# A change to a kernel

A Trainium2 kernel in Tile for eight cores. Each change is traced through the code before it is run; then its result is given, and at the end why.

## The inputs

From the reference program:

~~~python
D_MODEL = 1024
BATCH = 1
SEQ = 1024
DEPTH = 1
GDN_HEADS = 4
GDN_DK = 128
GDN_DV = 128
GDN_CONV = 4
GDN_CHUNK = 64
NSA_HEADS = 8
NSA_KV_HEADS = 2
NSA_DH = 64
CMP_BLOCK = 32
CMP_STRIDE = 16
CMP_HIDDEN = 256
SEL_BLOCK = 64
SEL_TOPK = 16
SEL_Q_BLOCK = 64
WINDOW = 512
WIN_Q_BLOCK = 128
FORCE_SCORE = 1e9
D_FF = 2816
FFN_CONV = 3
DN_ALPHA = (2 * DEPTH) ** 0.25
DN_BETA = (8 * DEPTH) ** -0.25
LN_EPS = 1e-5
RMS_EPS = 1e-6
GDN_QK = GDN_HEADS * GDN_DK
GDN_VW = GDN_HEADS * GDN_DV
NSA_QW = NSA_HEADS * NSA_DH
NSA_KVW = NSA_KV_HEADS * NSA_DH
IN_SIZES = (GDN_QK, GDN_QK, GDN_VW, GDN_VW, GDN_HEADS, GDN_HEADS,
            NSA_QW, NSA_KVW, NSA_KVW, NSA_KVW, NSA_KVW, NSA_KVW, NSA_KVW, 3 * NSA_HEADS,
            2 * D_MODEL)
D_IN = sum(IN_SIZES)
IN_SPLIT = [int(v) for v in np.cumsum(IN_SIZES)[:-1]]
kernel_name = "hybrid_gdn_nsa_convffn_deepnorm"
~~~

The reference program's inputs, by name, type and shape, before any split over the cores:

~~~text
x: bfloat16 [1, 1024, 1024]
w_in: bfloat16 [1, 1024, 5408]
gdn_conv_w: bfloat16 [1, 4, 1536]
gdn_a_log: bfloat16 [1, 4]
gdn_dt_bias: bfloat16 [1, 4]
gdn_norm_w: bfloat16 [1, 128]
cmp_pos_k: bfloat16 [1, 32, 64]
cmp_w1_k: bfloat16 [1, 2048, 256]
cmp_w2_k: bfloat16 [1, 256, 64]
cmp_pos_v: bfloat16 [1, 32, 64]
cmp_w1_v: bfloat16 [1, 2048, 256]
cmp_w2_v: bfloat16 [1, 256, 64]
w_branch_gdn: bfloat16 [1, 512, 1024]
w_branch_nsa: bfloat16 [1, 512, 1024]
w_out: bfloat16 [1, 1024, 1024]
ln1_g: bfloat16 [1, 1024]
ln1_b: bfloat16 [1, 1024]
w_up: bfloat16 [1, 1024, 5632]
ffn_conv_w: bfloat16 [1, 3, 5632]
w_down: bfloat16 [1, 2816, 1024]
ln2_g: bfloat16 [1, 1024]
ln2_b: bfloat16 [1, 1024]
~~~

## The kernel

This version passes the check below. Parts that the changes do not touch are left out, as marked.

~~~python
import numpy as np
import ml_dtypes
import concourse.bass as bass
import concourse.tile as tile
from concourse import mybir
from concourse.libnrt import PhysicalAddress
from concourse.replica_groups import get_dma_mask_from_physical, logical_to_physical_core_id
BF = mybir.dt.bfloat16
F32 = mybir.dt.float32
AF = mybir.ActivationFunctionType
ALU = mybir.AluOpType
AX = mybir.AxisListType
GROUPS = [list(range(8))]
NEG = -1e30
ALPHA = 2.0 ** 0.25
FG = [(0, 6), (6, 6), (12, 5), (17, 5)]
def input_shard_spec():
    return {}
def _consts():
    i = np.arange(128)
    P, C = i[:, None], i[None, :]
    ident = (P == C).astype(np.float32)
    half = (P // 64) == (C // 64)
# ... lines 24 to 51 left out
    cb = np.ascontiguousarray(np.concatenate(cols, 1)).astype(ml_dtypes.bfloat16)
# ... lines 53 to 56 left out
    f["p0"] = np.repeat((i < 64).astype(np.float32)[:, None], 128, 1)
    f["p1"] = np.repeat((i >= 64).astype(np.float32)[:, None], 128, 1)
    f["mq"] = np.where((P <= C) & half, 0.0, NEG)
    f["ma"] = np.where((P < C) & half, 0.0, NEG)
    f["hm"] = np.stack([(i < 64), (i >= 64)], 1).astype(np.float32)
    f["mhalf"] = np.full((128, 16), -0.5)
# ... lines 63 to 69 left out
def kernel(tc, ins, outs, dbg=None):
    nc = tc.nc
    V, S, G, T = nc.vector, nc.scalar, nc.gpsimd, nc.tensor
    cb_np, cbo, cf_np, cfo = _consts()
    cb_d = nc.inline_tensor(cb_np)
# ... lines 75 to 77 left out
    with st:
        P = st.enter_context(tc.sbuf_pool(name="P", bufs=1))
        AR = st.enter_context(tc.sbuf_pool(name="AR", bufs=1))
        R = st.enter_context(tc.sbuf_pool(name="R", bufs=2))
        PA = st.enter_context(tc.psum_pool(name="PA", bufs=3))
        PN = st.enter_context(tc.psum_pool(name="PN", bufs=1))
        PB = st.enter_context(tc.psum_pool(name="PB", bufs=2))
        cur = [0]
        def arena(name, shape, dt, at=None):
            n = int(np.prod(shape[1:])) * (2 if dt == BF else 4)
            n = (n + 31) // 32 * 32
            if at is None:
                at = cur[0]
                cur[0] += n
            return AR.tile(shape, dt, name=name, offset=at)
        def pa(shape, dt=F32):
            return PA.tile(shape, dt, name="pa", tag="pa")
        def pn(shape, dt=F32):
            return PN.tile(shape, dt, name="pn", tag="pn")
        def pb(shape, dt=F32):
            return PB.tile(shape, dt, name="pb", tag="pb")
        pid_sp = nc.sync.partition_id()
        pid_v = nc.vector.partition_id()
        def col(off, size, mult, div=1):
            e = pid_sp if div == 1 else pid_sp // div
            return bass.ds(e * mult + off, size)
        NCB = cb_np.shape[1] - 128
        cb = P.tile([128, NCB], BF, name="cb")
        cf = P.tile([128, cf_np.shape[1]], F32, name="cf")
        idt = P.tile([128, 128], BF, name="idt")
        def CB(k):
            o, n = cbo[k]
            return cb[:, o - 128:o - 128 + n]
        def CF(k):
            o, n = cfo[k]
            return cf[:, o:o + n]
        ident = idt[:]
        wbr = arena("wbr", [128, 8, 1024], BF)
        wout = arena("wout", [128, 8, 1024], BF)
# ... lines 117 to 125 left out
        va = arena("va", [128, 2, 8, 65], BF)
# ... lines 127 to 129 left out
        wt = arena("wt", [128, 8, 840], BF)
        wmix = arena("wmix", [128, 8, 256], BF)
        xT = arena("xT", [128, 8, 1026], BF)
        xs_at = cur[0]
        xs = arena("xs", [128, 8, 1024], BF)
        w1 = arena("w1", [128, 2, 16, 256], BF, at=xs_at)
        cur[0] = max(cur[0], E0 + 49152)
        E_end = cur[0]
        win = ins["w_in"]
        def ld(dst, src, eng=None):
            (eng or nc.sync).dma_start(out=dst, in_=src)
        def lw(c0, n, sl, dst=None):
            d = (wt if dst is None else dst)
            ld(d[:, :, c0:c0 + n], win[0, :, sl].rearrange("(k p) c -> p k c", p=128))
        xr = ins["x"][0].rearrange("(b p) d -> p b d", p=128)
        nc.scalar.dma_start(out=idt[:], in_=cb_d[:, 0:128])
        for i in range(4):
            ld(xs[:, 2 * i:2 * i + 2, :], xr[:, 2 * i:2 * i + 2, :], nc.scalar if i == 1 else nc.sync)
        lw(128, 128, col(512, 128, 128, 2))
        lw(0, 128, col(0, 128, 128, 2))
        lw(320, 64, col(1024, 64, 64))
        lw(256, 64, col(1536, 64, 64))
        cwq = P.tile([128, 4], BF, name="cwq")
        cwk = P.tile([128, 4], BF, name="cwk")
        cwv = P.tile([128, 4], BF, name="cwv")
        cw = ins["gdn_conv_w"]
        ld(cwq[:], cw[0, :, col(0, 128, 128, 2)].rearrange("j c -> c j"))
        ld(cwk[:], cw[0, :, col(512, 128, 128, 2)].rearrange("j c -> c j"))
        ld(cwv[64:128, :], cw[0, :, col(1024, 64, 64)].rearrange("j c -> c j"))
        lw(704, 64, col(2952, 64, 64, 4))
        lw(768, 64, col(3208, 64, 64, 4))
        lw(832, 1, col(2048, 1, 1, 2))
        lw(833, 1, col(2052, 1, 1, 2))
        lw(834, 3, col(3336, 3, 3))
        sc2 = P.tile([128, 2], BF, name="sc2")
        ld(sc2[:, 0:1], ins["gdn_a_log"][0:1, col(0, 1, 1, 2)].broadcast_to([128, 1]))
        ld(sc2[:, 1:2], ins["gdn_dt_bias"][0:1, col(0, 1, 1, 2)].broadcast_to([128, 1]))
        nw = P.tile([64, 1], BF, name="nw")
        ld(nw[:], ins["gdn_norm_w"][0:1, bass.ds((pid_sp % 2) * 64, 64)].rearrange("o c -> c o"))
        ld(cf[:], cf_d[:, :])
        lw(384, 64, col(2056, 64, 64))
        lw(448, 64, col(2824, 64, 64, 4))
        lw(512, 64, col(3080, 64, 64, 4))
        lw(576, 64, col(2568, 64, 64, 4))
        lw(640, 64, col(2696, 64, 64, 4))
        ld(cb[:], cb_d[:, 128:])
        lw(0, 128, col(3360, 128, 128), wmix)
        lw(128, 128, col(4384, 128, 128), wmix)
        w2 = P.tile([128, 2, 2, 128], BF, name="w2")
        G.memset(w2[:], 0.0)
        pe = P.tile([128, 2, 16], BF, name="pe")
        for i, sfx in enumerate("kv"):
            for par in range(2):
                ld(pe[par * 64:par * 64 + 64, i, :], ins["cmp_pos_" + sfx][0].rearrange("(l t) d -> t d l", t=2)[par])
            ld(w2[:, i, :, 0:64], ins["cmp_w2_" + sfx][0].rearrange("(k p) d -> p k d", p=128))
        def sl(n, o=0):
            return slice(o + n * 512, o + (n + 1) * 512)
        V.memset(xT[:, :, 0:2], 0.0)
        for b in range(8):
            p = pa([128, 8, 128], BF)
# ... lines 190 to 196 left out
        for i, sfx in enumerate("kv"):
            ld(w1[:, i, :, :], ins["cmp_w1_" + sfx][0].rearrange("(l q) h -> q l h", q=128))
        frow = R.tile([66, 2, 128], BF, name="frow", tag="frow", bufs=1)
        ld(frow[:], ins["ffn_conv_w"][0].rearrange("j (t p) -> (j t) p", p=128).rearrange("(a q) p -> q a p", q=66))
        lrow = R.tile([8, 2, 128], BF, name="lrow", tag="lrow", bufs=1)
        ld(lrow[:, 0, :], ins["ln1_g"][0].rearrange("(t p) -> t p", p=128))
        ld(lrow[:, 1, :], ins["ln1_b"][0].rearrange("(t p) -> t p", p=128))
        for r in range(2):
            src = ins["w_branch_gdn" if r == 0 else "w_branch_nsa"][0].rearrange("(k p) c -> p k c", p=128)
            ld(wbr[:, r * 4:r * 4 + 4, :], src)
        ld(wout[:], ins["w_out"][0].rearrange("(k p) c -> p k c", p=128))
        wu = ins["w_up"][0].rearrange("(k p) c -> p k c", p=128)
        def ldup(g):
            t0, n = FG[g]
            for r in range(2):
                for h in range(2):
                    ld(wup[g][:, 4 * h:4 * h + 4, r, :],
                       wu[:, 4 * h:4 * h + 4, r * 2816 + t0 * 128:r * 2816 + (t0 + n) * 128])
        cwf = P.tile([128, 12], F32, name="cwf")
        V.memset(cwf[:], 0.0)
        V.tensor_copy(cwf[:, 0:4], cwq[:])
        V.tensor_copy(cwf[:, 4:8], cwk[:])
        V.tensor_copy(cwf[64:128, 8:12], cwv[64:128, :])
        nwf = P.tile([64, 1], F32, name="nwf")
        V.tensor_scalar(nwf[:], nw[:], 0.5, None, ALU.mult)
        scf = P.tile([128, 2], F32, name="scf")
# ... lines 223 to 225 left out
        g1_at = cur[0]
        diag = arena("diag", [128, 12, 128], BF)
        for i in range(12):
            V.tensor_scalar(diag[:, i, :], ident, cwf[:, i:i + 1], None, ALU.mult)
        kp_at = cur[0]
        kpT = arena("kpT", [128, 1028], BF)
        qpT = arena("qpT", [128, 1028], BF)
        vp_at = cur[0]
        vpT = arena("vpT", [128, 1028], BF)
        V.memset(kpT[:, 0:3], 0.0)
        V.memset(qpT[:, 0:3], 0.0)
# ... lines 237 to 241 left out
        ncur = [N0]
        def arn(name, shape, dt):
            n = int(np.prod(shape[1:])) * (2 if dt == BF else 4)
            at = ncur[0]
            ncur[0] += (n + 31) // 32 * 32
            return AR.tile(shape, dt, name=name, offset=at)
        def two(eng_v, dst, src):
            if eng_v:
                V.tensor_copy(dst, src)
            else:
                S.copy(dst, src)
        def f4(shape):
            return R.tile(shape, F32, name="f4", tag="f4", bufs=4)
        def bc(t, n, m=8):
            return t.unsqueeze(2).broadcast_to([128, m, n])
        def bc4(a):
            return a.unsqueeze(1).broadcast_to([128, 4, 128])
        def proj(w, c0, evac, m=128):
            for n in range(2):
                p = pa([128, 512])
                for k in range(8):
                    T.matmul(p[0:m, :], w[:, k, c0:c0 + m], xT[:, k, 2 + n * 512:2 + (n + 1) * 512],
                             start=(k == 0), stop=(k == 7))
                evac(n, p)
        def projb(w, c0, evac, m=128):
            p = pb([128, 1024])
            for n in range(2):
                for k in range(8):
                    T.matmul(p[0:m, sl(n)], w[:, k, c0:c0 + m], xT[:, k, 2 + n * 512:2 + (n + 1) * 512],
                             start=(k == 0), stop=(k == 7))
                    if k % 2:
                        if k == 7:
                            evac(n, p[:, sl(n)])
                        yield 0.53
        def a2a(snd, rcv):
            with tc.collective(replica_groups=GROUPS, shared_outs=[rcv], sems=1) as cc:
                (r_,) = cc.sems
                cc.remote_dma_broadcast_einops(rcv, snd, remote_sem=r_, rearrange="R p S c -> S p R c")
                cc.wait_inc(r_, 16, acquire=[rcv])
        def exchange(src_rows, snd, rcv):
            p = pa([64, 8, 128], BF)
            for b in range(8):
                T.transpose(p[:, b, :], src_rows[:, b, :], ident)
            V.tensor_copy(snd[:, 0:4, 2:130], p[:, 0:4, :])
            S.copy(snd[:, 4:8, 2:130], p[:, 4:8, :])
            V.tensor_copy(snd[:, 1:8, 0:2], p[:, 0:7, 126:128])
            a2a(snd[:], rcv[:])
        ma_at = E_end + 67712
        def main():
            proj(wt, 128, lambda n, p: two(n, kpT[:, sl(n, 3)], p[:]))
            proj(wt, 0, lambda n, p: two(n, qpT[:, sl(n, 3)], p[:]))
            def ev_zv(n, p):
                S.copy(vpT[64:128, sl(n, 3)], p[64:128, :])
                th = f4([64, 512])
                S.activation(th[:], p[0:64, :], AF.Tanh, scale=0.5)
                V.scalar_tensor_tensor(th[:], th[:], 1.0, p[0:64, :], ALU.add, ALU.mult)
                G.tensor_scalar(gsrc[0:64, n * 4:n * 4 + 4, 2, 2:130],
                                th[:].rearrange("p (s c) -> p s c", s=4), nwf[:], None, ALU.mult)
            kq_at = cur[0]
            kqr = [arena("kqr%d" % i, [128, 8, 128], BF) for i in range(2)]
            ss = arena("ss", [128, 2, 8], F32)
            rn = arena("rn", [128, 2, 8], F32)
            def conv(i):
                src, d0, r = (kpT, 4, kqr[0]) if i == 0 else (qpT, 0, kqr[1])
                for hf in range(2):
                    hs = slice(4 * hf, 4 * hf + 4)
                    p = pa([128, 4, 128])
                    for b in range(4):
                        for j in range(4):
                            o = (hf * 4 + b) * 128 + j
                            T.matmul(p[:, b, :], src[:, o:o + 128], diag[:, d0 + j, :], start=(j == 0), stop=(j == 3))
                    th = f4([128, 4, 128])
                    S.activation(th[:], p[:], AF.Tanh, scale=0.5)
                    V.scalar_tensor_tensor(r[:, hs, :], th[:], 1.0, p[:], ALU.add, ALU.mult)
                    S.activation(th[:], r[:, hs, :], AF.Square)
                    V.tensor_reduce(ss[:, i, hs], th[:], AX.X, ALU.add)
                V.tensor_scalar(ss[:, i, :], ss[:, i, :], 4e-6, None, ALU.add)
                G.tensor_tensor(rn[:, i, :], ss[:, i, :], CF("mhalf")[:, 0:8], ALU.pow)
                if i:
                    V.tensor_scalar(rn[:, 1, :], rn[:, 1, :], 128.0 ** -0.5, None, ALU.mult)
            conv(0)
            sm = arena("sm", [128, 8, 5], F32)
            for b3 in range(0, 8, 3):
                nb = min(3, 8 - b3)
                p = pa([128, nb, 133])
                for b in range(nb):
                    bb = b3 + b
                    for k in range(8):
                        T.matmul(p[:, b, :], xT[:, k, 2 + bb * 128:2 + (bb + 1) * 128], wt[:, k, 704:837],
                                 start=(k == 0), stop=(k == 7))
                V.tensor_copy(sm[:, b3:b3 + nb, :], p[:, :, 128:133])
                S.copy(va[:, 0, b3:b3 + nb, 0:64], p[:, :, 0:64])
                S.copy(va[:, 1, b3:b3 + nb, 0:64], p[:, :, 64:128])
            conv(1)
            nea = P.tile([128, 1], F32, name="nea")
# ... lines 337 to 350 left out
            proj(wt, 256, ev_zv)
# ... lines 352 to 368 left out
            kn = arena("kn", [128, 8, 128], BF)
            qn = arena("qn", [128, 8, 128], BF)
            kT_at = cur[0]
            kT = arena("kT", [128, 8, 2, 128], BF)
            kde = arena("kde", [128, 8, 2, 128], BF, at=kp_at)
            qd = arena("qd", [128, 8, 128], BF)
            kvb = arena("kvb", [128, 8, 192], BF)
            DT = []
            dt_at = cur[0]
            for i, (row, mk) in enumerate(((0, "mq"), (5, "ma"))):
                dst = (kn, qn)[i]
                V.tensor_tensor(dst[:], kqr[i][:], bc(rn[:, i, :], 128), ALU.mult)
                if i:
                    yield 1.0
                p = pa([128, 8, 128], BF)
                for b in range(8):
                    T.transpose(p[:, b, :], dst[:, b, :], ident)
                S.copy(kT[:, :, i, :], p[:])
# ... lines 387 to 398 left out
                yield 1.0
            pv = pa([128, 8, 64])
            for b in range(8):
                for j in range(4):
                    T.matmul(pv[:, b, :], vpT[:, b * 128 + j:b * 128 + j + 128], diag[:, 8 + j, 64:128],
                             start=(j == 0), stop=(j == 3))
            thv = f4([128, 8, 64])
            S.activation(thv[:], pv[:], AF.Tanh, scale=0.5)
            V.scalar_tensor_tensor(thv[:], thv[:], 1.0, pv[:], ALU.add, ALU.mult)
            AT = arena("AT", [128, 8, 128], BF)
            QT = arena("QT", [128, 8, 128], BF)
# ... lines 410 to 418 left out
            for par in range(2):
                G.tensor_tensor(kde[:, :, par, :], kn[:], bc(kdf[:, :, par], 128), ALU.mult)
            G.tensor_tensor(qd[:], qn[:], bc(ge[:, 0, :], 128), ALU.mult)
            G.tensor_tensor(kvb[:, :, 128:192], thv[:], bc(vbf[:], 64), ALU.mult)
            V.tensor_tensor(kvb[:, :, 0:128], kn[:], bc(ge[:, 5, :], 128), ALU.mult)
            Tm = arena("Tm", [128, 8, 128], BF, at=kq_at)
            Um = arena("Um", [128, 8, 128], BF, at=kq_at + 2048)
            for lv in range(6):
                xbs = []
                for hf in range(2):
                    hs = slice(hf * 4, hf * 4 + 4)
                    mt = R.tile([128, 4, 128], BF, name="mt", tag="mt", bufs=3)
# ... lines 431 to 438 left out
                    else:
                        xb = R.tile([128, 4, 128], BF, name="xb", tag="xb", bufs=3)
# ... lines 441 to 457 left out
            PT = arena("PT", [128, 8, 2, 128], BF, at=kT_at)
            ET = arena("ET", [128, 8, 128], BF, at=g1_at)
            Sb = arena("Sb", [128, 16, 64], BF, at=vp_at)
# ... lines 461 to 463 left out
            def scan(n):
                b, par = n // 2, n % 2
                p = pa([128, 64])
                T.matmul(p[:], kde[:, b, par, :], u0[:, b, :], start=True, stop=(n == 0))
                if n == 0:
                    V.tensor_copy(Sb[:, 1, :], p[:])
                    V.tensor_copy(S32[:], p[:])
                else:
                    T.matmul(p[:], PT[:, b, par, :], Sb[:, n, :], start=False, stop=True)
                    V.scalar_tensor_tensor(Sb[:, n + 1, :], S32[:], ge[:, 2 + par, b:b + 1], p[:], ALU.mult, ALU.add)
                    V.scalar_tensor_tensor(S32[:], S32[:], ge[:, 2 + par, b:b + 1], p[:], ALU.mult, ALU.add)
            def prep1(j):
                p = pa([128, 2, 192])
                for b in range(2):
                    T.matmul(p[:, b, :], Um[:, j * 2 + b, :], kvb[:, j * 2 + b, :], start=True, stop=True)
                S.activation(kcn[:, 2 * j:2 * j + 2, :], p[:, :, 0:128], AF.Copy, scale=-1.0)
                S.copy(u0[:, 2 * j:2 * j + 2, :], p[:, :, 128:192])
            def prep2(j):
                p = pa([128, 2, 256])
                for b in range(2):
                    T.matmul(p[:, b, :], kcn[:, 2 * j + b, :], kde[:, 2 * j + b, :, :], start=True, stop=True)
                S.copy(PT[:, 2 * j:2 * j + 2, :, :], p[:].rearrange("p b (t c) -> p b t c", t=2))
                p = pa([128, 2, 128])
                for b in range(2):
                    bb = 2 * j + b
                    T.matmul(p[:, b, :], qd[:, bb, :], ident, start=True, stop=False)
                    T.matmul(p[:, b, :], kcn[:, bb, :], QT[:, bb, :], start=False, stop=True)
                S.copy(ET[:, 2 * j:2 * j + 2, :], p[:])
            def outp(j):
                po = pa([128, 2, 2, 64])
                for b in range(2):
                    bb = 2 * j + b
                    T.matmul(po[:, b, :, :], ET[:, bb, :], Sb[:, 2 * bb:2 * bb + 2, :], start=True, stop=False)
                    T.matmul(po[:, b, :, :], QT[:, bb, :], u0[:, bb, :].unsqueeze(1).broadcast_to([128, 2, 64]),
                             start=False, stop=True)
                S.copy(ocg[0:64, 2 * j:2 * j + 2, :], po[0:64, :, 0, :])
                S.copy(ocg[64:128, 2 * j:2 * j + 2, :], po[64:128, :, 1, :])
# ... lines 501 to 529 left out
            rsr = P.tile([128, 2, 4], F32, name="rsr")
# ... lines 531 to 561 left out
        def side():
# ... lines 563 to 566 left out
            ksT = arn("ksT", [128, 1024], BF)
            kwT = arn("kwT", [128, 1024], BF)
            kst = arn("kst", [128, 2, 1056], BF)
            mxp = arn("mxp", [128, 24, 66], BF)
# ... lines 571 to 574 left out
            G.memset(mxp[:], 0.0)
            def ev_q(n, p):
                S.activation(qm[0:64, sl(n)], p[0:64, :], AF.Copy, scale=0.125)
                V.tensor_copy(ksT[0:64, sl(n)], p[64:128, :])
                for q_ in (qs, qw, qc):
                    V.tensor_copy(q_[0:64, sl(n)], qm[0:64, sl(n)])
            yield from projb(wt, 384, ev_q)
            def ev_w(n, p):
                S.copy(kwT[0:64, sl(n)], p[0:64, :])
                V.tensor_copy(kst[0:64, 0, sl(n)], p[64:128, :])
                if n == 0:
                    S.copy(kst[64:128, 0, 0:511], p[64:128, 1:512])
                else:
                    S.copy(kst[64:128, 0, 511:1023], p[64:128, :])
            yield from projb(wt, 512, ev_w)
            def ev_vc(n, p):
                V.tensor_copy(kst[0:64, 1, sl(n)], p[0:64, :])
                if n == 0:
                    S.copy(kst[64:128, 1, 0:511], p[0:64, 1:512])
                else:
                    S.copy(kst[64:128, 1, 511:1023], p[0:64, :])
            yield from projb(wt, 640, ev_vc, 64)
            def ev_mix(t):
                def f(n, p):
                    S.activation(gsrc[:, n * 4:n * 4 + 4, t, 2:130], p.rearrange("p (s c) -> p s c", s=4),
                                 AF.Tanh, scale=0.5)
                return f
# ... lines 602 to 607 left out
            hid = arn("hid", [128, 2, 2, 64], BF)
# ... lines 609 to 636 left out
            def att_max(b, br):
                bs = slice(b * 128, (b + 1) * 128)
                k0 = 0 if br == 0 else max(0, b - 4)
                nt = b + 1 - k0
                kT_ = ksT if br == 0 else kwT
                far = br == 1 and b >= 4
                ps = pb([128, 1024])
                w = nt * 128
                for c in range(0, w, 512):
                    ce = min(w, c + 512)
                    has_d = c <= w - 128 < ce
                    has_f = far and c == 0
                    T.matmul(ps[:, c:ce], qm[0:65, bs], kT_[0:65, k0 * 128 + c:k0 * 128 + ce],
                             start=True, stop=not (has_d or has_f))
                    if has_f:
                        T.matmul(ps[:, 0:128], ident, CB("mfn"), start=False, stop=not has_d)
                    if has_d:
                        T.matmul(ps[:, w - 128:w], ident, CB("mcn"), start=False, stop=True)
                ix = b * 2 + br
                V.tensor_reduce(mxp[:, ix, 64:65], ps[:, 0:w], AX.X, ALU.max, negate=True)
                return 0.1 + w / 1900.0
# ... lines 658 to 673 left out
            sct = arn("sct", [128, 8, 64], F32)
# ... lines 675 to 681 left out
            def rows(h):
                ptr = pn([65, 2, 4, 128], BF)
                for br, qa in enumerate((qs, qw)):
                    for b in range(4):
                        T.transpose(ptr[:, br, b, :], mxp[:, (4 * h + b) * 2 + br, 0:65], ident)
                    V.tensor_copy(qa[64:65, sl(h)], ptr[64:65, br, :, :].rearrange("p b c -> p (b c)"))
# ... lines 688 to 699 left out
            pcT = arn("pcT", [128, 1024], BF)
# ... lines 701 to 707 left out
            def att_exp(b, br):
# ... lines 709 to 723 left out
                if br == 0:
                    pT = R.tile([128, 1024], BF, name="pT", tag="pT", bufs=3)
                else:
                    pT = R.tile([128, 640], BF, name="pW", tag="pW", bufs=3)
                S.activation(pT[:, 0:w], ps[:, 0:w], AF.Exp)
                return (pT, k0, nt), 0.1 + w / 1700.0
            def att_out(g, pTs):
# ... lines 731 to 739 left out
                rc = R.tile([128, 2, 3], F32, name="rc", tag="rc", bufs=2)
# ... lines 741 to 743 left out
                ot = R.tile([128, 2, 3, 64], F32, name="ot", tag="ot", bufs=1)
# ... lines 745 to 761 left out
        ax = P.tile([128, 8, 130], BF, name="ax")
        flag = P.tile([128, 1], F32, name="flag")
        with tc.manual_schedule(engines={mybir.EngineType.PE}):
            side_it = side()
            def fill(t):
                while t > 0:
                    try:
                        t -= next(side_it)
                    except StopIteration:
                        return
# ... lines 772 to 784 left out
        cur[0] = lx
        class QP:
            def tile(self, shape, dt, name):
                return arena(name, shape, dt)
        Q = QP()
# ... lines 790 to 794 left out
        mxt = [Q.tile([128, 3, 130], BF, name="mxt%d" % i) for i in range(2)]
        cur[0] = max(cur[0], lx + 12288)
        mx = Q.tile([128, 8, 130], BF, name="mx")
# ... lines 798 to 807 left out
        rr = Q.tile([128, 8, 130], F32, name="rr")
        rb = Q.tile([128, 2, 8, 130], BF, name="rb")
        pm = PB.tile([128, 2, 512], F32, name="pm", tag="pb")
# ... lines 811 to 821 left out
        mu = Q.tile([128, 130], F32, name="mu")
        sd = Q.tile([128, 130], F32, name="sd")
# ... lines 824 to 828 left out
        hT = Q.tile([128, 8, 130], BF, name="hT")
# ... lines 830 to 840 left out
        fcwf = P.tile([128, 132], F32, name="fcwf")
# ... lines 842 to 847 left out
        lnf = P.tile([128, 2, 8], F32, name="lnf")
# ... lines 849 to 861 left out
        y = PB.tile([128, 1024], F32, name="y", tag="pb")
# ... lines 863 to 866 left out
        def down(k):
            for hlf in range(2):
                hs = slice(hlf * 512, hlf * 512 + 512)
                T.matmul(y[:, hs], gT[:, k, :], wdn[:, k, hs] if k < 16 else wdn2[:, k - 16, hs],
                         start=(k == 0), stop=(k == 21))
                if k == 0:
                    for m in range(4 * hlf, 4 * hlf + 4):
                        T.matmul(y[:, m * 128:(m + 1) * 128], hT[:, m, 2:130], ident, start=False, stop=False)
# ... lines 875 to 897 left out
        cur[0] = E0
        ln2 = Q.tile([128, 2, 1024], BF, name="ln2")
        ld(ln2[:, 0, :], ins["ln2_g"][0:1, :].broadcast_to([128, 1024]))
        ld(ln2[:, 1, :], ins["ln2_b"][0:1, :].broadcast_to([128, 1024]))
        yn = Q.tile([128, 1024], BF, name="yn")
        bst = Q.tile([128, 2, 6], F32, name="bst")
        for i in range(2):
            V.bn_stats(bst[:, i, :], y[:, i * 512:(i + 1) * 512])
        mv = Q.tile([128, 2], F32, name="mv")
        V.bn_aggr(mv[:], bst[:])
        V.tensor_scalar(mv[:, 1:2], mv[:, 1:2], 1e-5 / ALPHA ** 2, None, ALU.add)
        rsd = Q.tile([128, 2], F32, name="rsd")
        G.tensor_tensor(rsd[:, 0:1], mv[:, 1:2], CF("mhalf")[:, 0:1], ALU.pow)
        V.scalar_tensor_tensor(rsd[:, 1:2], mv[:, 0:1], -1.0, rsd[:, 0:1], ALU.mult, ALU.mult)
        fo = Q.tile([128, 2, 512], BF, name="fo")
# ... lines 913 to 923 left out
        with tc.collective(replica_groups=GROUPS, shared_outs=halves, sems=2) as cc:
            for arm in tc.SwitchCoreId([mybir.EngineType.Pool]):
# ... lines 926 to 932 left out
                if me == 0:
                    for h in range(2):
                        cc.wait_inc(cc.sems[h], sum(bin(m).count("1") for m in masks), acquire=[halves[h]])
        with tc.If(pid_sp == 0):
            for h in range(2):
                nc.sync.dma_start(out=outr[:, h, :, :], in_=fall[:, h, :, :])
~~~

## The check

Each version is built for the chip and then run in the instruction-level simulator with its race detector on. The run must end, and the outputs must be finite and agree with the reference within bounds. A version can fail by a data race, a semaphore race, a deadlock, NaN or inf, wrong values, a read of memory that it has not written, or a refusal by the build. The simulator fills memory that was never written with NaN and refuses most reads of bytes that still belong to an earlier tile. Tile gives a tile its slot at its first write; tiles of one tag take their slots in the order in which the code first writes them, while other ready work may be reordered; a deadlock over slots is found when the kernel is built.

## Change 1, to the kernel above

~~~diff
--- before.py
+++ after.py
@@ -56,7 +56,7 @@
     f["tot"] = half.astype(np.float32)
     f["p0"] = np.repeat((i < 64).astype(np.float32)[:, None], 128, 1)
     f["p1"] = np.repeat((i >= 64).astype(np.float32)[:, None], 128, 1)
-    f["mq"] = np.where((P <= C) & half, 0.0, NEG)
+    f["mq"] = np.where((P <= C) & half, -0.5 * np.log(128.0), NEG)
     f["ma"] = np.where((P < C) & half, 0.0, NEG)
     f["hm"] = np.stack([(i < 64), (i >= 64)], 1).astype(np.float32)
     f["mhalf"] = np.full((128, 16), -0.5)
@@ -127,7 +127,7 @@
         gth = arena("gth", [128, 8, 3], F32)
         E0 = cur[0]
         wup = [None] * 4
-        wt = arena("wt", [128, 8, 840], BF)
+        wt = arena("wt", [128, 8, 712], BF)
         wmix = arena("wmix", [128, 8, 256], BF)
         xT = arena("xT", [128, 8, 1026], BF)
         xs_at = cur[0]
@@ -143,38 +143,33 @@
             ld(d[:, :, c0:c0 + n], win[0, :, sl].rearrange("(k p) c -> p k c", p=128))
         xr = ins["x"][0].rearrange("(b p) d -> p b d", p=128)
         nc.scalar.dma_start(out=idt[:], in_=cb_d[:, 0:128])
-        for i in range(4):
+        for i in range(2):
             ld(xs[:, 2 * i:2 * i + 2, :], xr[:, 2 * i:2 * i + 2, :], nc.scalar if i == 1 else nc.sync)
-        lw(128, 128, col(512, 128, 128, 2))
-        lw(0, 128, col(0, 128, 128, 2))
-        lw(320, 64, col(1024, 64, 64))
-        lw(256, 64, col(1536, 64, 64))
-        cwq = P.tile([128, 4], BF, name="cwq")
-        cwk = P.tile([128, 4], BF, name="cwk")
+        lw(0, 128, bass.ds((pid_sp % 2) * 512 + (pid_sp // 2) * 128, 128))
+        for i in range(2, 4):
+            ld(xs[:, 2 * i:2 * i + 2, :], xr[:, 2 * i:2 * i + 2, :])
+        cwo = P.tile([128, 4], BF, name="cwo")
         cwv = P.tile([128, 4], BF, name="cwv")
         cw = ins["gdn_conv_w"]
-        ld(cwq[:], cw[0, :, col(0, 128, 128, 2)].rearrange("j c -> c j"))
-        ld(cwk[:], cw[0, :, col(512, 128, 128, 2)].rearrange("j c -> c j"))
-        ld(cwv[64:128, :], cw[0, :, col(1024, 64, 64)].rearrange("j c -> c j"))
-        lw(704, 64, col(2952, 64, 64, 4))
-        lw(768, 64, col(3208, 64, 64, 4))
-        lw(832, 1, col(2048, 1, 1, 2))
-        lw(833, 1, col(2052, 1, 1, 2))
-        lw(834, 3, col(3336, 3, 3))
+        ld(cwo[:], cw[0, :, bass.ds((pid_sp % 2) * 512 + (pid_sp // 2) * 128, 128)].rearrange("j c -> c j"))
+        lw(704, 1, col(2048, 1, 1, 2))
+        lw(705, 1, col(2052, 1, 1, 2))
+        lw(706, 3, col(3336, 3, 3))
         sc2 = P.tile([128, 2], BF, name="sc2")
         ld(sc2[:, 0:1], ins["gdn_a_log"][0:1, col(0, 1, 1, 2)].broadcast_to([128, 1]))
         ld(sc2[:, 1:2], ins["gdn_dt_bias"][0:1, col(0, 1, 1, 2)].broadcast_to([128, 1]))
+        lw(128, 64, col(1536, 64, 64))
+        lw(192, 64, col(1024, 64, 64))
+        ld(cwv[64:128, :], cw[0, :, col(1024, 64, 64)].rearrange("j c -> c j"))
+        for i, c in enumerate((2824, 3080, 2568, 2696, 2952, 3208)):
+            lw(320 + 64 * i, 64, col(c, 64, 64, 4))
         nw = P.tile([64, 1], BF, name="nw")
         ld(nw[:], ins["gdn_norm_w"][0:1, bass.ds((pid_sp % 2) * 64, 64)].rearrange("o c -> c o"))
         ld(cf[:], cf_d[:, :])
-        lw(384, 64, col(2056, 64, 64))
-        lw(448, 64, col(2824, 64, 64, 4))
-        lw(512, 64, col(3080, 64, 64, 4))
-        lw(576, 64, col(2568, 64, 64, 4))
-        lw(640, 64, col(2696, 64, 64, 4))
-        ld(cb[:], cb_d[:, 128:])
+        lw(256, 64, col(2056, 64, 64))
         lw(0, 128, col(3360, 128, 128), wmix)
         lw(128, 128, col(4384, 128, 128), wmix)
+        ld(cb[:], cb_d[:, 128:])
         w2 = P.tile([128, 2, 2, 128], BF, name="w2")
         G.memset(w2[:], 0.0)
         pe = P.tile([128, 2, 16], BF, name="pe")
@@ -185,7 +180,7 @@
         def sl(n, o=0):
             return slice(o + n * 512, o + (n + 1) * 512)
         V.memset(xT[:, :, 0:2], 0.0)
-        for b in range(8):
+        def xtrans(b):
             p = pa([128, 8, 128], BF)
             for k in range(8):
                 T.transpose(p[:, k, :], xs[:, b, k * 128:(k + 1) * 128], ident)
@@ -194,8 +189,22 @@
                 S.copy(dst, p[:])
             else:
                 V.tensor_copy(dst, p[:])
+        opT = AR.tile([128, 1028], BF, name="opT", offset=E_end + 4128)
+        V.memset(opT[:, 0:3], 0.0)
+        for n in range(2):
+            for b in range(4 * n, 4 * n + 4):
+                xtrans(b)
+            p = pa([128, 512])
+            for k in range(8):
+                T.matmul(p[:], wt[:, k, 0:128], xT[:, k, 2 + n * 512:2 + (n + 1) * 512], start=(k == 0), stop=(k == 7))
+            if n:
+                V.tensor_copy(opT[:, 515:1027], p[:])
+            else:
+                S.copy(opT[:, 3:515], p[:])
         for i, sfx in enumerate("kv"):
-            ld(w1[:, i, :, :], ins["cmp_w1_" + sfx][0].rearrange("(l q) h -> q l h", q=128))
+            for h in range(2):
+                ld(w1[:, i, 8 * h:8 * h + 8, :],
+                   ins["cmp_w1_" + sfx][0].rearrange("(l q) h -> q l h", q=128)[:, 8 * h:8 * h + 8, :])
         frow = R.tile([66, 2, 128], BF, name="frow", tag="frow", bufs=1)
         ld(frow[:], ins["ffn_conv_w"][0].rearrange("j (t p) -> (j t) p", p=128).rearrange("(a q) p -> q a p", q=66))
         lrow = R.tile([8, 2, 128], BF, name="lrow", tag="lrow", bufs=1)
@@ -203,8 +212,10 @@
         ld(lrow[:, 1, :], ins["ln1_b"][0].rearrange("(t p) -> t p", p=128))
         for r in range(2):
             src = ins["w_branch_gdn" if r == 0 else "w_branch_nsa"][0].rearrange("(k p) c -> p k c", p=128)
-            ld(wbr[:, r * 4:r * 4 + 4, :], src)
-        ld(wout[:], ins["w_out"][0].rearrange("(k p) c -> p k c", p=128))
+            for h in range(2):
+                ld(wbr[:, r * 4 + 2 * h:r * 4 + 2 * h + 2, :], src[:, 2 * h:2 * h + 2, :])
+        for h in range(4):
+            ld(wout[:, 2 * h:2 * h + 2, :], ins["w_out"][0].rearrange("(k p) c -> p k c", p=128)[:, 2 * h:2 * h + 2, :])
         wu = ins["w_up"][0].rearrange("(k p) c -> p k c", p=128)
         def ldup(g):
             t0, n = FG[g]
@@ -212,11 +223,10 @@
                 for h in range(2):
                     ld(wup[g][:, 4 * h:4 * h + 4, r, :],
                        wu[:, 4 * h:4 * h + 4, r * 2816 + t0 * 128:r * 2816 + (t0 + n) * 128])
-        cwf = P.tile([128, 12], F32, name="cwf")
+        cwf = P.tile([128, 8], F32, name="cwf")
         V.memset(cwf[:], 0.0)
-        V.tensor_copy(cwf[:, 0:4], cwq[:])
-        V.tensor_copy(cwf[:, 4:8], cwk[:])
-        V.tensor_copy(cwf[64:128, 8:12], cwv[64:128, :])
+        V.tensor_copy(cwf[:, 0:4], cwo[:])
+        V.tensor_copy(cwf[64:128, 4:8], cwv[64:128, :])
         nwf = P.tile([64, 1], F32, name="nwf")
         V.tensor_scalar(nwf[:], nw[:], 0.5, None, ALU.mult)
         scf = P.tile([128, 2], F32, name="scf")
@@ -224,16 +234,13 @@
         osg = arena("osg", [64, 8, 130], BF)
         G.memset(osg[:, 0, 0:2], 0.0)
         g1_at = cur[0]
-        diag = arena("diag", [128, 12, 128], BF)
-        for i in range(12):
+        diag = arena("diag", [128, 8, 128], BF)
+        for i in range(8):
             V.tensor_scalar(diag[:, i, :], ident, cwf[:, i:i + 1], None, ALU.mult)
-        kp_at = cur[0]
-        kpT = arena("kpT", [128, 1028], BF)
-        qpT = arena("qpT", [128, 1028], BF)
+        assert cur[0] == E_end + 4128
+        cur[0] += 2080
         vp_at = cur[0]
         vpT = arena("vpT", [128, 1028], BF)
-        V.memset(kpT[:, 0:3], 0.0)
-        V.memset(qpT[:, 0:3], 0.0)
         G.memset(vpT[:], 0.0)
         G.memset(gsrc[:, 0, :, 0:2], 0.0)
         G.memset(gsrc[64:128, :, 2, :], 0.0)
@@ -273,6 +280,19 @@
                         if k == 7:
                             evac(n, p[:, sl(n)])
                         yield 0.53
+        def send(rcv, src, dst_of, peers_of, ns):
+            with tc.collective(replica_groups=GROUPS, shared_outs=[rcv], sems=1) as cc:
+                for arm in tc.SwitchCoreId([mybir.EngineType.Pool]):
+                    me = arm.logical % 8
+                    core = [logical_to_physical_core_id(arm.logical - me + r, arm.node_id_4, trn_type="TRN2")
+                            for r in range(8)]
+                    inc = 0
+                    for r in peers_of(me):
+                        to = PhysicalAddress.from_phys(core[r], node_id=arm.node_id_4)
+                        cc.remote_dma(dst_of(me), src, remote_sem=cc.sems[0], pid=to.pnc, routing_id=to.rid,
+                                      dma_engine_mask=get_dma_mask_from_physical(core[me], core[r]))
+                        inc += bin(get_dma_mask_from_physical(core[r], core[me])).count("1")
+                    cc.wait_inc(cc.sems[0], inc, acquire=[rcv], expected_ns=ns)
         def a2a(snd, rcv):
             with tc.collective(replica_groups=GROUPS, shared_outs=[rcv], sems=1) as cc:
                 (r_,) = cc.sems
@@ -288,8 +308,6 @@
             a2a(snd[:], rcv[:])
         ma_at = E_end + 67712
         def main():
-            proj(wt, 128, lambda n, p: two(n, kpT[:, sl(n, 3)], p[:]))
-            proj(wt, 0, lambda n, p: two(n, qpT[:, sl(n, 3)], p[:]))
             def ev_zv(n, p):
                 S.copy(vpT[64:128, sl(n, 3)], p[64:128, :])
                 th = f4([64, 512])
@@ -297,42 +315,48 @@
                 V.scalar_tensor_tensor(th[:], th[:], 1.0, p[0:64, :], ALU.add, ALU.mult)
                 G.tensor_scalar(gsrc[0:64, n * 4:n * 4 + 4, 2, 2:130],
                                 th[:].rearrange("p (s c) -> p s c", s=4), nwf[:], None, ALU.mult)
+            sm = arena("sm", [128, 8, 5], F32)
+            p = pa([128, 8, 5])
+            for b in range(8):
+                for k in range(8):
+                    T.matmul(p[:, b, :], xT[:, k, 2 + b * 128:2 + (b + 1) * 128], wt[:, k, 704:709],
+                             start=(k == 0), stop=(k == 7))
+            V.tensor_copy(sm[:], p[:])
+            proj(wt, 128, ev_zv)
             kq_at = cur[0]
-            kqr = [arena("kqr%d" % i, [128, 8, 128], BF) for i in range(2)]
-            ss = arena("ss", [128, 2, 8], F32)
-            rn = arena("rn", [128, 2, 8], F32)
-            def conv(i):
-                src, d0, r = (kpT, 4, kqr[0]) if i == 0 else (qpT, 0, kqr[1])
-                for hf in range(2):
-                    hs = slice(4 * hf, 4 * hf + 4)
-                    p = pa([128, 4, 128])
-                    for b in range(4):
-                        for j in range(4):
-                            o = (hf * 4 + b) * 128 + j
-                            T.matmul(p[:, b, :], src[:, o:o + 128], diag[:, d0 + j, :], start=(j == 0), stop=(j == 3))
-                    th = f4([128, 4, 128])
-                    S.activation(th[:], p[:], AF.Tanh, scale=0.5)
-                    V.scalar_tensor_tensor(r[:, hs, :], th[:], 1.0, p[:], ALU.add, ALU.mult)
-                    S.activation(th[:], r[:, hs, :], AF.Square)
-                    V.tensor_reduce(ss[:, i, hs], th[:], AX.X, ALU.add)
-                V.tensor_scalar(ss[:, i, :], ss[:, i, :], 4e-6, None, ALU.add)
-                G.tensor_tensor(rn[:, i, :], ss[:, i, :], CF("mhalf")[:, 0:8], ALU.pow)
-                if i:
-                    V.tensor_scalar(rn[:, 1, :], rn[:, 1, :], 128.0 ** -0.5, None, ALU.mult)
-            conv(0)
-            sm = arena("sm", [128, 8, 5], F32)
-            for b3 in range(0, 8, 3):
-                nb = min(3, 8 - b3)
-                p = pa([128, nb, 133])
-                for b in range(nb):
-                    bb = b3 + b
-                    for k in range(8):
-                        T.matmul(p[:, b, :], xT[:, k, 2 + bb * 128:2 + (bb + 1) * 128], wt[:, k, 704:837],
-                                 start=(k == 0), stop=(k == 7))
-                V.tensor_copy(sm[:, b3:b3 + nb, :], p[:, :, 128:133])
-                S.copy(va[:, 0, b3:b3 + nb, 0:64], p[:, :, 0:64])
-                S.copy(va[:, 1, b3:b3 + nb, 0:64], p[:, :, 64:128])
-            conv(1)
+            r = arena("kqr", [128, 8, 128], BF)
+            kqn = arena("kqn", [128, 8, 128], BF)
+            kq2 = arena("kq2", [128, 2, 8, 128], BF)
+            ss = arena("ss", [128, 8], F32)
+            rn = arena("rn", [128, 8], F32)
+            for hf in range(2):
+                hs = slice(4 * hf, 4 * hf + 4)
+                p = pa([128, 4, 128])
+                for b in range(4):
+                    for j in range(4):
+                        o = (hf * 4 + b) * 128 + j
+                        T.matmul(p[:, b, :], opT[:, o:o + 128], diag[:, j, :], start=(j == 0), stop=(j == 3))
+                th = f4([128, 4, 128])
+                S.activation(th[:], p[:], AF.Tanh, scale=0.5)
+                V.scalar_tensor_tensor(r[:, hs, :], th[:], 1.0, p[:], ALU.add, ALU.mult)
+                S.activation(th[:], r[:, hs, :], AF.Square)
+                V.tensor_reduce(ss[:, hs], th[:], AX.X, ALU.add)
+            V.tensor_scalar(ss[:], ss[:], 4e-6, None, ALU.add)
+            G.tensor_tensor(rn[:], ss[:], CF("mhalf")[:, 0:8], ALU.pow)
+            V.tensor_tensor(kqn[:], r[:], bc(rn[:], 128), ALU.mult)
+            send(kq2[:], kqn[:], lambda me: kq2[:, me % 2, :, :], lambda me: (me, me ^ 1), 2500)
+            p = pa([128, 2, 256])
+            for t in range(2):
+                for k in range(8):
+                    T.matmul(p[:, t, :], wt[:, k, 320 + 128 * t:448 + 128 * t], xq[:, k, :], start=(k == 0), stop=(k == 7))
+            S.copy(kvs[:, 0:2, :], p[:])
+            p = pa([128, 2, 128])
+            for b in range(2):
+                for k in range(8):
+                    T.matmul(p[:, b, :], xq[:, k, b * 128:(b + 1) * 128], wt[:, k, 576:704], start=(k == 0), stop=(k == 7))
+            S.copy(kvs[:, 2, :], p[:].rearrange("p b c -> p (b c)"))
+            send(kvr[:], kvs[:], lambda me: kvr[:, :, (me % 4) * 256:(me % 4) * 256 + 256],
+                 lambda me: tuple(me // 4 * 4 + i for i in range(4)), 4000)
             nea = P.tile([128, 1], F32, name="nea")
             S.activation(nea[:], scf[:, 0:1], AF.Exp)
             x2 = arena("x2", [128, 16], F32)
@@ -348,7 +372,6 @@
             V.scalar_tensor_tensor(sp[:], x2[:], 0.0, lnv[:], ALU.max, ALU.add)
             gg = arena("gg", [128, 8], F32)
             V.tensor_scalar(gg[:], sp[:, 0:8], nea[:], -1.0, ALU.mult, ALU.mult)
-            proj(wt, 256, ev_zv)
             pg = pa([128, 4, 8])
             for i, nm in enumerate(("cum", "tot", "p0", "p1")):
                 T.matmul(pg[:, i, :], CF(nm), gg[:], start=True, stop=True)
@@ -366,24 +389,26 @@
             V.tensor_scalar(vbf[:], ge[:, 4, :], 0.5, None, ALU.mult)
             S.activation(gth[:], sm[:, :, 2:5], AF.Tanh, scale=0.5)
             V.tensor_scalar(gth[:], gth[:], 0.5, 0.5, ALU.mult, ALU.add)
-            kn = arena("kn", [128, 8, 128], BF)
-            qn = arena("qn", [128, 8, 128], BF)
+            geq = arena("geq", [128, 8], F32)
+            V.tensor_scalar(geq[:], ge[:, 0, :], 128.0 ** -0.5, None, ALU.mult)
+            pv = pa([128, 8, 64])
+            for b in range(8):
+                for j in range(4):
+                    T.matmul(pv[:, b, :], vpT[:, b * 128 + j:b * 128 + j + 128], diag[:, 4 + j, 64:128],
+                             start=(j == 0), stop=(j == 3))
+            thv = f4([128, 8, 64])
+            S.activation(thv[:], pv[:], AF.Tanh, scale=0.5)
+            V.scalar_tensor_tensor(thv[:], thv[:], 1.0, pv[:], ALU.add, ALU.mult)
+            kvb = arena("kvb", [128, 8, 192], BF)
+            G.tensor_tensor(kvb[:, :, 128:192], thv[:], bc(vbf[:], 64), ALU.mult)
+            yield 4.2
             kT_at = cur[0]
             kT = arena("kT", [128, 8, 2, 128], BF)
-            kde = arena("kde", [128, 8, 2, 128], BF, at=kp_at)
+            kde = arena("kde", [128, 8, 2, 128], BF, at=g1_at)
             qd = arena("qd", [128, 8, 128], BF)
-            kvb = arena("kvb", [128, 8, 192], BF)
             DT = []
             dt_at = cur[0]
             for i, (row, mk) in enumerate(((0, "mq"), (5, "ma"))):
-                dst = (kn, qn)[i]
-                V.tensor_tensor(dst[:], kqr[i][:], bc(rn[:, i, :], 128), ALU.mult)
-                if i:
-                    yield 1.0
-                p = pa([128, 8, 128], BF)
-                for b in range(8):
-                    T.transpose(p[:, b, :], dst[:, b, :], ident)
-                S.copy(kT[:, :, i, :], p[:])
                 d = arena("dt%d" % i, [128, 8, 128], BF)
                 for hf in range(2):
                     pr = pa([128, 4, 128])
@@ -396,15 +421,15 @@
                         V.scalar_tensor_tensor(e[:, b, :], pr[:, b, :], gq[:, 0, bb:bb + 1], CF(mk), ALU.subtract, ALU.add)
                     S.activation(d[:, hf * 4:hf * 4 + 4, :], e[:], AF.Exp)
                 DT.append(d)
-                yield 1.0
-            pv = pa([128, 8, 64])
-            for b in range(8):
-                for j in range(4):
-                    T.matmul(pv[:, b, :], vpT[:, b * 128 + j:b * 128 + j + 128], diag[:, 8 + j, 64:128],
-                             start=(j == 0), stop=(j == 3))
-            thv = f4([128, 8, 64])
-            S.activation(thv[:], pv[:], AF.Tanh, scale=0.5)
-            V.scalar_tensor_tensor(thv[:], thv[:], 1.0, pv[:], ALU.add, ALU.mult)
+            yield 1.0
+            qn, kn = kq2[:, 0, :, :], kq2[:, 1, :, :]
+            for i, src in enumerate((kn, qn)):
+                p = pa([128, 8, 128], BF)
+                for b in range(8):
+                    T.transpose(p[:, b, :], src[:, b, :], ident)
+                S.copy(kT[:, :, i, :], p[:])
+            yield 1.0
+            at_at = cur[0]
             AT = arena("AT", [128, 8, 128], BF)
             QT = arena("QT", [128, 8, 128], BF)
             for hf in range(4):
@@ -417,10 +442,9 @@
                 V.tensor_tensor(QT[:, hs, :], p[:, :, 1, :], DT[0][:, hs, :], ALU.mult)
                 yield 0.5
             for par in range(2):
-                G.tensor_tensor(kde[:, :, par, :], kn[:], bc(kdf[:, :, par], 128), ALU.mult)
-            G.tensor_tensor(qd[:], qn[:], bc(ge[:, 0, :], 128), ALU.mult)
-            G.tensor_tensor(kvb[:, :, 128:192], thv[:], bc(vbf[:], 64), ALU.mult)
-            V.tensor_tensor(kvb[:, :, 0:128], kn[:], bc(ge[:, 5, :], 128), ALU.mult)
+                G.tensor_tensor(kde[:, :, par, :], kn, bc(kdf[:, :, par], 128), ALU.mult)
+            G.tensor_tensor(qd[:], qn, bc(geq[:], 128), ALU.mult)
+            V.tensor_tensor(kvb[:, :, 0:128], kn, bc(ge[:, 5, :], 128), ALU.mult)
             Tm = arena("Tm", [128, 8, 128], BF, at=kq_at)
             Um = arena("Um", [128, 8, 128], BF, at=kq_at + 2048)
             for lv in range(6):
@@ -456,8 +480,8 @@
             kcn = arena("kcn", [128, 8, 128], BF, at=dt_at)
             u0 = arena("u0", [128, 8, 64], BF, at=dt_at + 2048)
             PT = arena("PT", [128, 8, 2, 128], BF, at=kT_at)
-            ET = arena("ET", [128, 8, 128], BF, at=g1_at)
-            Sb = arena("Sb", [128, 16, 64], BF, at=vp_at)
+            ET = arena("ET", [128, 8, 128], BF, at=vp_at)
+            Sb = arena("Sb", [128, 16, 64], BF, at=at_at)
             S32 = arena("S32", [128, 64], F32)
             ocg = arena("ocg", [128, 8, 64], BF)
             V.memset(Sb[:, 0, :], 0.0)
@@ -559,41 +583,40 @@
                 yield 1.0
         held = {}
         ocn = arn("ocn", [128, 8, 64], BF)
+        sh_at = ncur[0]
+        kvr = arn("kvr", [128, 3, 1024], BF)
+        kvs = arn("kvs", [128, 3, 256], BF)
+        ksT_at = ncur[0]
+        xq = arn("xq", [128, 8, 256], BF)
+        V.tensor_copy(xq[:], xT[:, :, bass.ds((pid_v % 4) * 256 + 2, 256)])
+        def over(name, shape, dt, at):
+            n = int(np.prod(shape[1:])) * (2 if dt == BF else 4)
+            return AR.tile(shape, dt, name=name, offset=sh_at + at)
         def side():
             qm = arn("qm", [128, 1024], BF)
             qs = arn("qs", [128, 1024], BF)
             qw = arn("qw", [128, 1024], BF)
             qc = arn("qc", [128, 1024], BF)
-            ksT = arn("ksT", [128, 1024], BF)
-            kwT = arn("kwT", [128, 1024], BF)
+            ksT = AR.tile([128, 1024], BF, name="ksT", offset=ksT_at)
+            kwT = AR.tile([128, 1024], BF, name="kwT", offset=ksT_at + 2048)
             kst = arn("kst", [128, 2, 1056], BF)
-            mxp = arn("mxp", [128, 24, 66], BF)
             G.memset(kst[:, :, 1016:1056], 0.0)
             G.memset(qm[64:65, :], 0.0)
             G.memset(ksT[64:65, :], 1.0)
             G.memset(kwT[64:65, :], 1.0)
-            G.memset(mxp[:], 0.0)
             def ev_q(n, p):
                 S.activation(qm[0:64, sl(n)], p[0:64, :], AF.Copy, scale=0.125)
-                V.tensor_copy(ksT[0:64, sl(n)], p[64:128, :])
                 for q_ in (qs, qw, qc):
                     V.tensor_copy(q_[0:64, sl(n)], qm[0:64, sl(n)])
-            yield from projb(wt, 384, ev_q)
-            def ev_w(n, p):
-                S.copy(kwT[0:64, sl(n)], p[0:64, :])
-                V.tensor_copy(kst[0:64, 0, sl(n)], p[64:128, :])
-                if n == 0:
-                    S.copy(kst[64:128, 0, 0:511], p[64:128, 1:512])
-                else:
-                    S.copy(kst[64:128, 0, 511:1023], p[64:128, :])
-            yield from projb(wt, 512, ev_w)
-            def ev_vc(n, p):
-                V.tensor_copy(kst[0:64, 1, sl(n)], p[0:64, :])
-                if n == 0:
-                    S.copy(kst[64:128, 1, 0:511], p[0:64, 1:512])
-                else:
-                    S.copy(kst[64:128, 1, 511:1023], p[0:64, :])
-            yield from projb(wt, 640, ev_vc, 64)
+            yield from projb(wt, 256, ev_q, 64)
+            V.tensor_copy(ksT[0:64, :], kvr[0:64, 0, :])
+            V.tensor_copy(kwT[0:64, :], kvr[64:128, 0, :])
+            V.tensor_copy(kst[0:64, 0, 0:1024], kvr[0:64, 1, :])
+            G.tensor_copy(kst[64:128, 0, 0:1023], kvr[0:64, 1, 1:1024])
+            V.tensor_copy(kst[0:64, 1, 0:1024], kvr[64:128, 1, :])
+            G.tensor_copy(kst[64:128, 1, 0:1023], kvr[64:128, 1, 1:1024])
+            for i in range(2):
+                V.tensor_copy(va[:, i, :, 0:64], kvr[:, 2, :].rearrange("p (b r d) -> p r b d", b=8, r=2)[:, i, :, :])
             def ev_mix(t):
                 def f(n, p):
                     S.activation(gsrc[:, n * 4:n * 4 + 4, t, 2:130], p.rearrange("p (s c) -> p s c", s=4),
@@ -605,6 +628,8 @@
             V.tensor_copy(ax[:], xT[:, :, bass.ds(pid_v * 128, 130)])
             V.tensor_copy(flag[:], cb[:, bass.ds(pid_v + (cbo["flag"][0] - 128), 1)])
             a2a(gsrc[:].rearrange("p r t c -> p r (t c)"), grecv[:].rearrange("p r t c -> p r (t c)"))
+            mxp = over("mxp", [128, 24, 66], BF, 0)
+            G.memset(mxp[:], 0.0)
             hid = arn("hid", [128, 2, 2, 64], BF)
             peb = arn("peb", [128, 4], F32)
             for i in range(2):
@@ -671,7 +696,7 @@
             pc = pn([128, 8, 64])
             for b in range(8):
                 T.matmul(pc[:, b, :], qm[0:65, b * 128:(b + 1) * 128], kca[0:65, 0:64], start=True, stop=True)
-            sct = arn("sct", [128, 8, 64], F32)
+            sct = over("sct", [128, 8, 64], F32, 3168)
             V.tensor_tensor(sct[:], pc[:], CB("ccn").rearrange("p (b n) -> p b n", b=8), ALU.add)
             mxc = arn("mxc", [128, 8], F32)
             V.tensor_reduce(mxc[:], sct[:], AX.X, ALU.max, negate=True)
@@ -697,7 +722,7 @@
             for b in (6, 7):
                 for br in range(2):
                     yield att_max(b, br)
-            pcT = arn("pcT", [128, 1024], BF)
+            pcT = over("pcT", [128, 1024], BF, 5216)
             pp = pb([128, 1024])
             for n in range(2):
                 T.matmul(pp[:, sl(n)], kca[0:65, :], qc[0:65, sl(n)], start=True, stop=False)
~~~

### Trace

1. Hunks in order.
 - `mq` gains a constant. `wt` shrinks from 840 to 712 columns. The x and weight loads are reordered and the columns renumbered. `cwo` replaces `cwq`/`cwk`.
 - `xtrans` plus a one-head projection into `opT` at `E_end + 4128`. Bulk loads are split. `cwf` and `diag` go from 12 to 8 entries.
 - New `send`, a collective with `SwitchCoreId` and one semaphore.
 - `main` is reworked: `sm`, `kqr`, `kqn`, `kq2`, two sends, `geq`, `kvb` moved earlier, `kde` at `g1_at`, `ET` at `vp_at`, `Sb` at `at_at`.
 - New `kvr`, `kvs`, `xq`; `ksT`/`kwT` over `xq`; `mxp`, `sct`, `pcT` over `kvr`/`kvs`. `side` copies K and V out of `kvr`.

2. Columns against the input layout. The sizes sum to q 0, k 512, v 1024, z 1536, heads 2048 and 2052, NSA q 2056, six K/V groups from 2568 in steps of 128, gates 3336, mix 3360. Core 5 loads `(5 % 2) * 512 + 2 * 128` = 768, which is k of head 2; core 4 loads 256, q of head 2. `lw(128, 64, col(1536...))` and `lw(192, 64, col(1024...))` put z in rows 0-63 and v in rows 64-127, as `ev_zv` reads them. The six K/V blocks fill 320 to 703, and the five scalars 704 to 708, inside 712. The gates slice `wt[:, k, 704:709]` matches. All agree.

3. Is the q scale lost? The old `rn[:, 1, :]` carried `128.0 ** -0.5`; that line is gone. `QT` multiplies by `DT[0]`, built with `CF("mq")`, whose exponent now includes -0.5·ln 128, so exp gives the same factor. `qd` uses `geq`, which is `ge[:, 0, :]` times the same factor. Both readers of q are covered, once each; `mq` feeds only `DT[0]` in printed code.

4. Arena bytes. `osg` is 8·130·2 = 2080 and `diag` 8·128·2 = 2048, so `cur[0]` is `E_end + 4128` and the assert holds, provided no arena call hides in the few lines before `osg`. `opT` takes 2056 of the 2080 reserved; `vpT` starts at +6208. `kde` runs from +2080 for 4096 bytes to +6176, covering `diag` and most of `opT`, short of `vpT`. The last reader of `diag` is the `pv` loop and of `opT` the convolution, both earlier in the program. `ET` (2048) fits over `vpT`.

5. The E region: `wt` 11392, `wmix` 4096, `xT` 16416, `xs` 16384 total 48288, so `max(cur[0], E0 + 49152)` now picks 49152, where the old sum was 50336. `E_end` falls by 1184. In `arn`, the removed 4096 + 3168 + 2048 + 2048 = 11360 is replaced by 6144 + 1536 + 4096 = 11776, a growth of 416. The main arena falls by about 3100. `N0` and the uses of `ma_at` are left out, so the total cannot be formed; growth is small.

6. `send`, increments. Receiver `me` sums the popcounts of mask(`core[r]`, `core[me]`); sender r uses mask(`core[me]`, `core[r]`) in its own naming, the same pair direction. For kq the peers are me and me ^ 1, a symmetric relation; for kvr they are the four cores of me // 4 · 4, also symmetric. The wait asks for the whole sum on one semaphore, so no partial mixture satisfies it. For kq, core 5 counts increments from 5 and 4 only. The final collective counts mask bits the same way.

7. `send`, data. `kqn` [128, 8, 128] goes to `kq2[:, me % 2, :, :]`; cores 4 and 5 fill slots 0 (q) and 1 (k), which `qn, kn` unpack. `kvs` [128, 3, 256] goes to columns (me % 4)·256; trips 0, 256, 512, 768 cover all 1024. Nothing in either receive buffer stays unwritten.

8. K/V contents. `xq` starts at 2, 258, 514 or 770 and ends at most at 1026, the width of `xT`. t = 0 gives the column groups 2824 over 3080, copied to `ksT` and `kwT`; t = 1 gives 2568 over 2696, copied to `kst` planes 0 and 1. These are the old destinations. Third plane: block 2·(me % 4) + b, 128 columns as two groups of 64; the `"p (b r d) -> p r b d"` view returns them to `va[:, 0]` (2952) and `va[:, 1]` (3208). The shifted half writes columns 0-1022 and column 1023 stays at the memset zero, as before.

9. PSUM. `p` [128, 2, 256] fp32 fills one bank. Each group's start clears the bank's written-bits, but groups run one after another and the Trainium skill's PSUM page says the data stays. `[128, 8, 5]` is likewise sequential. No pending group is disturbed.

10. GpSimd operands. `G.tensor_copy(kst[64:128, 0, 0:1023], kvr[0:64, 1, 1:1024])` has SBUF on both sides, with input and output starting at different partitions. Is that legal? The Trainium skill does not list a ban, and its GPSIMD page warns of Pool instructions that read partitions another core wrote, which presumes such reads. It overlaps the earlier Pool memset of columns 1016-1055, a write after write on one engine. That page says consecutive Pool instructions are no barrier between cores; the semaphores are Tile's, and the whole `kvr` wait lies on the path of the copy. This stays a small residual.

11. Overlays and lifetimes. `G.memset(ksT[64:65, :], 1.0)` first touches the bytes of `xq`. The readers of `xq` are in `main` before its first `yield 4.2`; the driver loop is left out, but if `main` leads, side starts after them. The eight 0.53 yields of `projb` cover 4.24, so the `kvr` copies come at the next fill, after the send is written. `mxp` (0-3168), `sct` (3168-5216), `pcT` (5216-7264) fit in 7680 and are first written after the copies out of `kvr`.

12. Can `Um` overwrite `kqn` while its remote copy still reads? `Um` sits at `kq_at + 2048`, exactly `kqn`. The receive wait proves only arrivals, with the self copy among them, not that the copy to me ^ 1 has been read. The release depends on Tile tracking `src` of `cc.remote_dma` as a read; no printed line shows an untracked source, and Tile generates all semaphores. `Tm` lies on `kqr`, and `kq2` starts at `kq_at + 4096`, clear of both.

13. `Sb` on `AT`. Both are 2048 bytes, and `Sb` is first written after the level loop; part of that loop is left out. The printed consumers after it (`prep1`, `prep2`, `outp`) use `Um`, `QT`, `kcn`, not `AT`.

14. Slots and deadlock. The `f4` order is two for zv, two for the convolution, then `thv`, which needs a slot that one of these four frees, such as the zv tile that `G.tensor_scalar` frees. That Pool operation needs no later tile, and the sends read only `kqn` and `kvs`, made from earlier PE work. PE order puts both sends' producers ahead of every consumer of `kq2` and `kvr`. All cores issue the two collectives in one program order. No cycle appears.

15. Weighing. No certain fault was found. The riskiest new access is the remote read of `kqn` under `Um`, which rests on Tile's dependency tracking of `cc.remote_dma(dst_of(me), src, ...)`; next come hidden layout lines and a data race at step 10. The scale, columns, counts and coverage all close, so a pass is forecast.

Verdict before the run: it passes the check (chance of passing: 75 in 100).

### Result

The version was refused by the build.

~~~text
AssertionError: expected contiguous dims after the partition dim: ap=[[3072, 128], [1024, 3], [1, 256]]
~~~

## Why change 1 failed

Another version passed the same check. Against the failing version (the hunks that bear on the fault; 2 others are left out):

~~~diff
--- before.py
+++ after.py
@@ -355,8 +360,9 @@
                 for k in range(8):
                     T.matmul(p[:, b, :], xq[:, k, b * 128:(b + 1) * 128], wt[:, k, 576:704], start=(k == 0), stop=(k == 7))
             S.copy(kvs[:, 2, :], p[:].rearrange("p b c -> p (b c)"))
-            send(kvr[:], kvs[:], lambda me: kvr[:, :, (me % 4) * 256:(me % 4) * 256 + 256],
-                 lambda me: tuple(me // 4 * 4 + i for i in range(4)), 4000)
+            send([(kq2[:], kqn[:], lambda me: kq2[:, me % 2, :, :], lambda me: (me, me ^ 1), 2500),
+                  (kvr[:], kvs[:].rearrange("p t c -> p (t c)"), lambda me: kvr[:, me % 4, :],
+                   lambda me: tuple(me // 4 * 4 + i for i in range(4)), 4000)])
             nea = P.tile([128, 1], F32, name="nea")
             S.activation(nea[:], scf[:, 0:1], AF.Exp)
             x2 = arena("x2", [128, 16], F32)
@@ -584,7 +590,7 @@
         held = {}
         ocn = arn("ocn", [128, 8, 64], BF)
         sh_at = ncur[0]
-        kvr = arn("kvr", [128, 3, 1024], BF)
+        kvr = arn("kvr", [128, 4, 768], BF)
         kvs = arn("kvs", [128, 3, 256], BF)
         ksT_at = ncur[0]
         xq = arn("xq", [128, 8, 256], BF)
@@ -609,14 +615,19 @@
                 for q_ in (qs, qw, qc):
                     V.tensor_copy(q_[0:64, sl(n)], qm[0:64, sl(n)])
             yield from projb(wt, 256, ev_q, 64)
-            V.tensor_copy(ksT[0:64, :], kvr[0:64, 0, :])
-            V.tensor_copy(kwT[0:64, :], kvr[64:128, 0, :])
-            V.tensor_copy(kst[0:64, 0, 0:1024], kvr[0:64, 1, :])
-            G.tensor_copy(kst[64:128, 0, 0:1023], kvr[0:64, 1, 1:1024])
-            V.tensor_copy(kst[0:64, 1, 0:1024], kvr[64:128, 1, :])
-            G.tensor_copy(kst[64:128, 1, 0:1023], kvr[64:128, 1, 1:1024])
+            def js(t):
+                return t.rearrange("p (j s) -> p j s", j=4)
+            V.tensor_copy(js(ksT[0:64, :]), kvr[0:64, :, 0:256])
+            V.tensor_copy(js(kwT[0:64, :]), kvr[64:128, :, 0:256])
             for i in range(2):
-                V.tensor_copy(va[:, i, :, 0:64], kvr[:, 2, :].rearrange("p (b r d) -> p r b d", b=8, r=2)[:, i, :, :])
+                src = kvr[64 * i:64 * i + 64, :, 256:512]
+                V.tensor_copy(js(kst[0:64, i, 0:1024]), src)
+                d = js(kst[64:128, i, 0:1024])
+                G.tensor_copy(d[:, :, 0:255], src[:, :, 1:256])
+                G.tensor_copy(d[:, 0:3, 255], src[:, 1:4, 0])
+            for i in range(2):
+                V.tensor_copy(va[:, i, :, 0:64].rearrange("p (j b) d -> p j b d", j=4),
+                              kvr[:, :, 512:768].rearrange("p j (b r d) -> p j b r d", b=2, r=2)[:, :, :, i, :])
             def ev_mix(t):
                 def f(n, p):
                     S.activation(gsrc[:, n * 4:n * 4 + 4, t, 2:130], p.rearrange("p (s c) -> p s c", s=4),
~~~

The rule comes from the message: the builder wants contiguous dims after the partition dim. The printed pattern `[[3072, 128], [1024, 3], [1, 256]]` fits one operand only. `kvr` is [128, 3, 1024], so a partition row has 3·1024 = 3072 elements.

The second send's destination is `kvr[:, :, (me % 4) * 256:(me % 4) * 256 + 256]`: three runs of 256 with step 1024. Contiguity needs step 256. `send` hands this to `cc.remote_dma(dst_of(me), src, ...)`; every value of `me` gives the same steps, so only the offset varies.

The other remote operands are contiguous. `kvs` [128, 3, 256] is one run of 768. `kqn` and `kq2[:, me % 2, :, :]` step 128 over 8 runs of 128, one run of 1024.

The repair makes `kvr` [128, 4, 768], still 3072 elements, so `kvr[:, me % 4, :]` is one run of 768, and flattens the source to `"p t c -> p (t c)"`. Readers follow: `js` splits the targets into four blocks, K/V planes come from columns 0:256 and 256:512, and `va` from 512:768. The one-column shift takes its block edge from `src[:, 1:4, 0]`. That cures the layout rather than silencing the check.

On a chip. The build refuses this version, so no program exists and nothing reaches a chip.

The trace in hindsight. Step 7 stopped short. It quoted "columns (me % 4)·256" and checked only coverage: "trips 0, 256, 512, 768 cover all 1024". The shape was assumed legal for a remote copy. Step 10 tested operand legality for GpSimd copies alone; no step formed the access pattern of the `cc.remote_dma` operands. `kvr = arn("kvr", [128, 3, 1024], BF)` beside the 256-wide slice gives step 1024 against run 256 at once. The other send, by contrast, indexes a whole slot, and `a2a` is called on `"p r t c -> p r (t c)"` views.

Steps 6, 10 and 12 speak of a wait without saying who makes it, and their conclusions do not turn on that. By default `cc.wait_inc` executes nothing; it declares a count, and this core's later accesses of the `acquire` buffers, `kq2` or `kvr`, wait for it. The popcount sums and the byte totals of steps 4 and 5 recount correctly.

To carry over. When a change adds a remote DMA, write out [step, count] for its source and destination and check that the dims after the partition dim form one contiguous run. For `cc.remote_dma` on an SBUF tile, as here, a column slice across several planes fails; a whole slot passes.
